# A change to a kernel

A Trainium2 kernel in raw Bass. Each change is traced through the code before it is run; then its result is given, and at the end why.

## The inputs

From the reference program:

~~~python
D_MODEL = 1024
BATCH = 1
SEQ = 256
DEPTH = 1
HEAD_DIM = 64
N_SWA_HEADS = 8
N_SWA_KV = 2
WINDOW = 128
BLOCK = 128
N_DSA_HEADS = 4
N_IDX_HEADS = 4
IDX_DIM = 64
TOPK_MAX = 256
N_MEM_HEADS = 4
MEM_LEN = 256
N_BRANCH = 3
D_FF = 4 * D_MODEL
ROPE_THETA = 10000.0
EPS = 1e-6
SWA_WIDTH = N_SWA_HEADS * HEAD_DIM
SWA_KV_WIDTH = N_SWA_KV * HEAD_DIM
DSA_WIDTH = N_DSA_HEADS * HEAD_DIM
MEM_WIDTH = N_MEM_HEADS * HEAD_DIM
IN_SPLITS = (SWA_WIDTH, SWA_KV_WIDTH, SWA_KV_WIDTH,
             DSA_WIDTH, HEAD_DIM, HEAD_DIM,
             N_IDX_HEADS * IDX_DIM, IDX_DIM, N_IDX_HEADS,
             MEM_WIDTH, N_BRANCH * D_MODEL)
D_IN = sum(IN_SPLITS)
DEPTH_2 = 2
N_A_LAYERS = DEPTH_2 // 2
N_B_LAYERS = DEPTH_2 - N_A_LAYERS
DN_ALPHA = (2.0 * DEPTH_2) ** 0.25
DN_BETA = (8.0 * DEPTH_2) ** -0.25
LN_EPS = 1e-5
FFN_DIM = int(math.ceil(8 * D_MODEL / 3 / 256)) * 256
SGU_HIDDEN = 4 * D_MODEL
SGU_HALF = SGU_HIDDEN // 2
SGU_GROUPS = 8
SGU_CHUNK = 128
N_HEADS = 16
def setup_inputs(seed=0):
    out = dict(first_inputs(seed))
    for name, value in second_inputs(seed + 1).items():
        if name != "x":
            out[name + "_2"] = value
    return out
def setup_inputs(seed=0):
    import zlib
    import numpy as np
    out = dict(_drawn_inputs(seed))
    spreads = {}
    factors = {'g_mix': 3.291,
     'b_gate': 8.0,
     'sinks': 23.624,
     'g_mem': 8.0,
     'g_mlp': 3.131,
     'g_final': 2.758,
     'rel_table_2': 4.062,
     'sgu_ln_g_2': 8.0,
     'sgu_ln_b_2': 51.02,
     'sgu_b_s_2': 4.737,
     'cmp_b1_2': 22.891}
    for name, (base, spread) in spreads.items():
        noise = np.random.default_rng([zlib.crc32(name.encode()), seed]).standard_normal(out[name].shape)
        drawn = base * np.exp(spread * noise) if base else spread * noise
        out[name] = jnp.asarray(drawn.astype(out[name].dtype))
    for name, factor in factors.items():
        out[name] = (out[name] * factor).astype(out[name].dtype)
    return out
~~~

## The kernel

This version passes the check below. Parts that the changes do not touch are left out, as marked.

~~~python
from contextlib import ExitStack
import numpy as np
import concourse.bass as bass
from concourse import mybir
F32 = mybir.dt.float32
I32 = mybir.dt.int32
BF16 = mybir.dt.bfloat16
F32R = mybir.dt.float32r
ACT = mybir.ActivationFunctionType
ALU = mybir.AluOpType
AX = mybir.AxisListType
P = 128
S = 256
NB = S // P
D = 1024
KT = D // P
HD = 64
# ... lines 18 to 48 left out
NH, NG = 16, 4
N_CMP = S // 16 - 1
CMP_KEYS = [sum(16 * n + 31 <= (b + 1) * P - 1 for n in range(N_CMP)) for b in range(NB)]
N_REL = 2 * P + P - 1
N_FFN = 4
MLP_BODY, FFN_BODY = 3, 2
V_BG, N_VEC = 0, 3
V_B1, V_PE, N_COLV = KT * N_VEC, KT * N_VEC + 4, KT * N_VEC + 4 + 32
# ... lines 57 to 96 left out
def plan_tiles():
# ... lines 98 to 102 left out
    def shared_norm(n, tiles):
        return half_norm(n, 0) + [("n", n, 1, 0), tiles[0], ("n", n, 1, 1), tiles[1]]
    def ffn(f):
        first = [("f", f, 0, t) for t in range(2)]
        rest = [(kind, f, c, t) for c in range(1, FFN_CHUNKS) for kind in ("a1", "a3") for t in range(2)]
        if f in TOK:
            return shared_norm(TOK[f], first) + rest[0:2] + [("ht", f)] + rest[2:]
        return first + rest
    def mix(steps):
        out = []
        for s in steps:
            if s[0] == "G":
                out += [("g", 2 * s[1] + s[2])]
            elif s[0] == "T":
                out += [("T", s[1], p) for p in range(4)]
        return out
    names += norm(0) + [("p", g, b) for g in range(2) for b in range(NB)]
    names += half_norm(1, 0) + [("p", 2, 0)] + half_norm(1, 1) + [("p", 2, 1), ("vec",)]
    names += [("p", 3, b) for b in range(NB)]
    names += [("mk", f) for f in range(2)] + [("mv", b) for b in range(NB)]
    names += [("g", 0)] + [("turn", i) for i in range(-(-N_TURN // 2))] + [("g", 1)]
    names += mix(MIX1)
    names += [("mw", j) for j in range(KT // 2)] + [("mg", ft) for ft in range(KT)]
    names += shared_norm(2, [("m", 0), ("m", 1)])
    names += [("ma", 2, 0), ("hm", 0), ("hm", 1), ("rel",), ("ma", 2, 1)]
    names += [("ma", c, f) for c in range(3, MLP_CHUNKS) for f in range(2)]
    names += ffn(0) + [("wst", i) for i in range(2)]
    names += shared_norm(4, [("sv", 0, b) for b in range(NB)])
    names += [("sv", g, b) for g in range(1, 4) for b in range(NB)]
    names += [("su", i) for i in range(15)] + [("mix", i) for i in range(2)] + [("su", 15)]
    names += [("mix", i) for i in range(2, 16)]
    names += ffn(1)
    names += shared_norm(6, [("kv", b) for b in range(NB)])
    names += [("kT", s, f) for s in (0, 1, 2, 4) for f in range(2)]
# ... lines 137 to 143 stand in the diff
    names += [("q", 6), ("ct", 0), ("ov", 0), ("q", 7), ("cs", 1)]
    for i in range(1, N_PAIR):
        names += probs(i) + [("ov", i)]
        if i == 2:
            names += [("ct", 1)]
    names += ffn(3) + norm(9)
    held, out, turn = [0] * 8, {}, 0
    begun = {}
    for seq, name in enumerate(names):
        if name[0] == "n" and name[1] in (3, 4, 5, 6, 8) and name[2:] == (0, 0):
            f = {n: f for f, n in TOK.items()}.get(name[1])
            tiles = {4: ("sv", 0), 6: ("kv",)}.get(name[1], ("f", f, 0))
            for tile in (name, tiles + (0,), ("n", name[1], 0, 1), tiles + (1,)):
                begun[tile], turn = turn % 4, turn + 1
        if name in SHARED_ACC:
            bank = SHARED_ACC[name]
        elif name in begun:
            bank = begun[name]
        elif name[0] == "m":
            bank = 3 * name[1]
        elif name[0] == "ma":
            bank = (2 * name[1] + name[2]) % MLP_BODY
        elif name[0:3] == ("n", 1, 1):
            bank = 6 + name[3]
        elif name[0:2] == ("p", 0):
            bank = 6 + name[2]
        elif name[0:2] == ("n", 2):
            bank = 2 + name[3]
        elif name[0] == "hm":
            bank = 3 * name[1]
        elif name[0] == "rel":
            bank = 6
        elif name[0] == "vec":
            bank = 5
        elif name == ("cr", 1):
            bank = 4
        elif name[0:2] == ("ch", 1):
# ... lines 181 to 254 left out
    at = 4 * n + 2 * b + h
    return at if at else 1
def rows_made(n, b, h):
    at = sum(3 if m in SHARED else 4 for m in range(n)) + 2 * b + h + 1
# ... lines 259 to 263 left out
def both(n, half):
    return (half, half + 2) if n < 2 else (2 * half, 2 * half + 1)
# ... lines 266 to 277 left out
def two_blocks(nc, t, out):
    ctx = ExitStack()
    with ctx:
        def sb(name, shape, dt=F32):
            return ctx.enter_context(nc.sbuf_tensor(name, shape, dt))
        def place(offset):
# ... lines 284 to 293 left out
        place(128)
# ... lines 295 to 302 left out
        place(128)
        with nc.sbuf_tensor("shared_rows", [P, 3 * MLP_BODY * 512], F32) as shared_rows:
            pass
        hid = sb("hid", [P, MLP_BODY, 512])
        hid_hi = sb("hid_hi", [P, MLP_BODY, 2, S], F32R)
        hid_lo = sb("hid_lo", [P, MLP_BODY, 2, S], F32R)
        hid_tok = hid[:, 2, :].rearrange("p (b c) -> p b c", b=NB)
        place(128)
# ... lines 311 to 316 left out
        place(192)
        split = sb("split", [P, SPLIT, 2, UNIT + SPARE], F32R)
        place(128)
# ... lines 320 to 322 left out
        colv = sb("colv", [P, N_COLV])
# ... lines 324 to 350 left out
        def take(at, *shape, of=None):
            n = int(np.prod(shape))
            a = (arena if of is None else of)[:, at[0]:at[0] + n]
            at[0] += n
            if len(shape) == 1:
                return a
            names = "abcd"[:len(shape)]
            return a.rearrange("p (%s) -> p %s" % (" ".join(names), " ".join(names)),
                               **{x: s for x, s in zip(names[:-1], shape[:-1])})
# ... lines 360 to 363 left out
        at = [0]
        memt = take(at, NB, D, of=shared_rows)
        vec_rows = take(at, D, of=shared_rows)[0:N_VEC]
        pe_rows = take(at, P, of=shared_rows)[0:32]
        b1_rows = take(at, P, of=shared_rows)[0:4]
        g_mix_rows = take(at, D, of=shared_rows)
        roped = take([0], NB, R_COLS, of=shared_rows)
        rel = [xn_flat.rearrange("p (h s) -> p h s", s=S), take([0], NH // 2, S, of=shared_rows)]
        at = [NH // 2 * S]
        pc = take(at, NB, NH, 32, of=shared_rows)
        pcT = take(at, NG, S, of=shared_rows)
        at = [2 * KT * S]
        rel_rows = take(at, NH)[0:33]
        onehot = take(at, N_REL)[0:33]
        rel_out = take(at, N_REL)
        rel_wide = take(at, P)[0:33]
        at = [2 * KT * S]
        proj = take(at, NB, C_GATE)
        qkT = take(at, N_TURN, S)
        rope_tmp = qkT[:].rearrange("p a s -> p (a s)")[:, 0:4 * NB * 10 * 32].rearrange(
            "p (x b h e) -> p x b h e", x=4, b=NB, h=10)
        gate_rest = take(at, 6, S)
        kmT = take(at, 2, S)
        vm = take(at, NB, S)
        isc = take(at, NB, S)
        maskD = take(at, NB, S)
        def gate_tile(i):
            return gate_rest[:, i, :] if i < 6 else shared_rows[:, (i - 6) * S:(i - 5) * S]
        both_hT = (hT_hi, hT_lo)
        both_two = (two[:, 0], two[:, 1])
        at = [0]
        uT = take(at, 16, S)
        vtok = take(at, NB, SGU)
        ws = vtok[:, 0, 0:GROUPS * P].rearrange("p (g s) -> p g s", g=GROUPS)
        wsT = take(at, GROUPS, P)
        sgu_g = take(at, SGU)
        sgu_b = take(at, SGU)
        bs_bc = take(at, GROUPS * P)
        at = [0]
        qT = take(at, 8, S)
        prob_late = take(at, 8, S)
        k_cmp = take(at, 2, 2, 2, S)
        k_att = take(at, 2, 2, 2, S)
        vv = take(at, 2 * NB, NG, HD)
        cx_all = take(at, 2 * 16 * NG * 16)
# ... lines 409 to 415 stand in the diff
        sc = take(at, 2, NB, 8, 16)
        cw2 = take(at, 2, 2, HD)
        nsa_g = take(at, NB, 3 * NH)
        nsa_gT = take(at, S)[0:3 * NH, :]
        rel_dram = nc.dram_tensor("rel_scratch", (NH, P, N_REL), F32, kind="Internal")
        ident = const[:, K_ID:K_ID + P]
        mask_swa = const[:, K_SWA:K_SWA + S]
        mask_causal = const[:, K_CAUSAL:K_CAUSAL + S]
        freq = const[:, K_FREQ:K_FREQ + 32]
        row_valid = const[:, K_ROW:K_ROW + 1]
        arrived = [sem(f"arrived{i}") for i in range(SLOTS)]
        half_done = sem("half_done")
        unit_used = sem("unit_used")
        hi_ready = sem("hi_ready")
        split_ready = sem("split_ready")
        hT_rounded = sem("hT_rounded")
        first_in, first_hi, first_lo = ([sem(f"first_{what}{u}") for u in range(2)] for what in ("in", "hi", "lo"))
        g_mix_in, g_mix_ready, g_mem_in = sem("g_mix_in"), sem("g_mix_ready"), sem("g_mem_in")
        g_mix_zeroed, ident_made = sem("g_mix_zeroed"), sem("ident_made")
        turned_by_dve = sem("turned_by_dve")
        tile_done = sem("tile_done")
        tile_read = [sem(f"tile_read{i}") for i in range(8)]
        x_in = [[sem("x_in00"), sem("x_in01")], [sem("x_in1")]]
        mem_in, ident_in, const_in, vec_in, rel_in, sink_ld, pos_in = (
            sem(n) for n in ("mem_in", "ident_in", "const_in", "vec_in", "rel_in", "sink_ld", "pos_in"))
        fills = sem("fills")
        gb_in = sem("gb_in")
        sgu_in = sem("sgu_in")
        cw2_in = sem("cw2_in")
        cmp_in, cmp_used = [sem(f"cmp_in{h}") for h in range(2)], sem("cmp_used")
        rel_wide_ready, rel_stored, rel_back = (
            sem("rel_wide_ready"), sem("rel_stored"), [sem(f"rel_back{i}") for i in range(2)])
        cols_ready = sem("cols_ready")
# ... lines 449 to 485 left out
        def frees(name):
            return tile_read[TILES[name][0]]
# ... lines 488 to 495 left out
        def halves(q, n):
            place = split_slot(q)
            if place == EXTRA:
                return [r.rearrange("p k s -> p (k s)")[:, 0:n] for r in both_two]
            if place == IN_ARENA:
                return [old_rows[:, part, 0:n] for part in range(2)]
            at = split_shift(q)
            return [split[:, place, part, at:at + n] for part in range(2)]
# ... lines 504 to 514 left out
        def attention(n):
            tiles = []
            if n < 2:
                for h in range(8):
# ... lines 519 to 521 left out
                    tiles.append((qkT[part, T_QS + j, n * P:(n + 1) * P], qkT[part, T_KS, 0:w], w,
                                  mask_swa[:, S - w:S], 0.125, sinks[:, h:h + 1],
                                  [proj[:, k, C_VS + kv * HD:C_VS + (kv + 1) * HD] for k in range(n + 1)],
                                  64 * (h % 2), (h // 2) * P))
            else:
                for b in range(NB):
                    for h in (0, 2, 1, 3):
# ... lines 529 to 531 left out
                        if n == 2:
                            tiles.append((qkT[part, T_QM + h // 2, qs], kmT[part, h // 2, :], S, zeros[:, :], 0.125,
                                          GONE, [vm[:, k, h * HD:(h + 1) * HD] for k in range(NB)], *o))
                        else:
                            w = P * (b + 1)
                            tiles.append((qkT[part, T_QD + h // 2, qs], qkT[part, T_KD, 0:w], w, maskD[:, b, 0:w],
                                          0.125, GONE,
                                          [proj[:, k, C_VD:C_VD + HD] for k in range(b + 1)], *o))
# ... lines 540 to 561 left out
        def _(sp):
# ... lines 563 to 567 left out
            def wide(w, c0, half, n=2 * UC):
                return up(w, c0, n)[:, half * 4:half * 4 + 4, :]
# ... lines 570 to 603 left out
            def load(name):
# ... lines 605 to 613 left out
                if from_two_places(name):
                    pair, half = wide_pair(name)
                    for j, (w, c0) in enumerate(pair):
                        sp.dma_start(ring[:, u % SLOTS, :].rearrange("p (k c) -> p k c", k=4)[:, :, j * UC:(j + 1) * UC],
                                     wide(w, c0, half, UC)).then_inc(arrived[u % SLOTS], 16)
# ... lines 619 to 718 left out
        def _(pe):
            owed = [0]
            def mm(o, lhsT, rhs, start, stop):
                ins = pe.matmul(o, lhsT, rhs, start=start, stop=stop)
                return ins
# ... lines 724 to 742 left out
            def up_T_split(o, unit, c0, n, norm=None, act=both_hT):
                for k in range(KT):
                    if norm is not None:
                        normed(norm, NB - 1, k)
                    for w, a, start, stop in passes(k, KT - 1):
                        ins = mm(o, unit[w][:, k, c0:c0 + n], two_streams(act[a][:, k, :]), start, stop)
# ... lines 749 to 751 left out
            def up_T_parts(o, unit, c0):
                for k in range(KT):
                    ins = mm(o[:, :], unit[0][:, k, c0:c0 + P],
# ... lines 755 to 757 left out
                for k in range(KT):
                    ins = mm(o[:, 0:S], unit[1][:, k, c0:c0 + P], two_streams(hT_hi[:, k, :]), False, k == KT - 1)
                return ins
            def up_tok_split(o, unit, n, b, act=both_hT):
                for k in range(KT):
                    for w, a, start, stop in passes(k, KT - 1):
                        ins = mm(o, act[a][:, k, b * P:(b + 1) * P], two_streams(unit[w][:, k, 0:n]), start,
# ... lines 765 to 768 left out
            def branch(o, unit, k0, ks, cols, at):
                for k in range(ks):
                    for w, a, start, stop in passes(k, ks - 1):
                        ins = mm(o, unit[w][:, k0 + k, cols], two_streams(both_two[a][:, at + k, :]), start,
# ... lines 773 to 775 left out
            def down_half(unit, act, b, opens=False):
                for k in range(2):
                    for w, a, start, _ in passes(k, 1):
                        for h in range(2):
                            ins = mm(acc[b * 2 + h][:, :], act(a, k)[:, b * P:(b + 1) * P],
# ... lines 781 to 787 left out
            def down_last(before, last, n):
                units = [before]
                def add(u, b, h, ks=range(2)):
                    unit, act = units[u]
                    for k in ks:
                        for w, a, _, stop in passes(k, 1):
                            ins = mm(acc[b * 2 + h][:, :], act(a, k)[:, b * P:(b + 1) * P],
# ... lines 795 to 808 left out
                if n in SHARED:
                    unit, act = units[1]
                    for j, (k, w, a) in enumerate((k, w, a) for k in range(2) for w, a in ((0, 0), (0, 1), (1, 0))):
                        if j == 2:
                            turn_rows(n, 0, 0)
                        ins = mm(acc[3][:, :], act(a, k)[:, P:2 * P], two_streams(unit[w][:, k, 512:1024]), False, j == 5)
# ... lines 815 to 821 left out
            def wide_products(o, name, half, b, w, a, ks=range(4), stop=False):
                unit = parts(name, 4)
                for k in ks:
                    start = (half, k, w, a) == (0, 0, 0, 0)
                    ins = mm(o[:, :], both_hT[a][:, 4 * half + k, b * P:(b + 1) * P], two_streams(unit[w][:, k, :]),
# ... lines 827 to 893 left out
            def keep_warm(n):
                nil = zeros[:, :].bitcast(BF16)
                for _ in range(n):
                    settle(mm(acc[2][:, :], nil[:, 0:P], nil[:, 0:512], True, True))
# ... lines 898 to 900 left out
            def spread_gain():
# ... lines 902 to 904 left out
                for h in range(2):
                    settle(mm(acc[h][:, :], one_row[used], g_mix_rows[used, h * 512:(h + 1) * 512], True, True
# ... lines 907 to 971 left out
            place = open_tile(("vec",))
            for k in range(KT):
                settle(turn(place[:, k * N_VEC:(k + 1) * N_VEC], vec_rows[:, k * P:(k + 1) * P], N_VEC))
            turn(place[:, V_B1:V_B1 + 4], b1_rows, 4)
            turn(place[:, V_PE:V_PE + 32], pe_rows, 32).then_inc(tile_done, 1)
            have(("proj", WIDE_PROJ))
            for b in range(NB):
                n = C_GATE - WIDE_PROJ * UC
                place = open_tile(("p", 3, b))
                up_tok_split(place[:, 0:n], parts(("proj", WIDE_PROJ), KT), n, b).then_inc(tile_done, 1)
# ... lines 982 to 1018 left out
            def index_scores(half):
                tiles = [open_pair(("I", 2 * half + a)) for a in range(2)]
                for b in range(NB):
                    w = P * (b + 1)
                    for a in range(2):
                        part = slice(64 * a, 64 * a + 64)
                        ins = mm(tiles[a][:, b * S:b * S + w], qkT[part, T_QI + half, b * P:(b + 1) * P],
# ... lines 1026 to 1030 left out
            def score_pairs(n, half):
                tiles = attention(n)
                pairs = both(n, half)
                o = [open_pair((n, p)) for p in pairs]
                for a in range(2):
                    for p, bank in zip(pairs, o):
                        q, k, w = tiles[2 * p + a][:3]
                        ins = mm(bank[:, a * S:a * S + w], q, k, True, True)
# ... lines 1039 to 1055 left out
            def values(n, pairs):
# ... lines 1057 to 1065 left out
                for p, a, k in order:
                    _, _, w, _, _, _, v, part, col = tiles[2 * p + a]
                    last = k == w // P - 1
                    ins = mm(o_bank[part:part + 64, col:col + P], v[k], probT[:, (4 * n + p) % 4, a, k, :], k == 0, last)
# ... lines 1070 to 1074 left out
            def batch(step):
# ... lines 1076 to 1082 left out
                else:
                    for half in range(2):
                        values(n, both(n, half))
# ... lines 1086 to 1117 left out
            def mlp(n):
                def turn_hidden(c):
# ... lines 1120 to 1122 left out
                    for ft in range(2):
                        for b in range(NB):
                            ins = turn(o[:, ft * S + b * P:ft * S + (b + 1) * P],
                                       hid[:, c, b * S + ft * P:b * S + (ft + 1) * P])
# ... lines 1127 to 1160 left out
                mm(o[:, 0:N_REL], rel_wide, onehot, True, True).then_inc(tile_done, 1)
# ... lines 1162 to 1178 left out
            def ffn(f, between=None):
# ... lines 1180 to 1216 left out
                def chunk(c):
# ... lines 1218 to 1225 left out
                    if c == 0 and f not in TOK:
                        for m in range(2):
                            tile_copied(pe, ("ch", 1, m))
# ... lines 1229 to 1274 left out
            def mix(ft):
                g = ft // 2
                o = open_tile(("mix", ft))
                for b in range(NB):
                    ins = mm(o[:, b * P:(b + 1) * P], vtok[:, b, ft * P:(ft + 1) * P], wsT[:, g, :], True, True)
# ... lines 1280 to 1309 left out
                for f in range(2):
                    up_T_split(tiles[f][:, 0:S], parts(("kv", s), KT), f * P, P).then_inc(tile_done, 1)
                owed[0] += 1
            def compress(s):
                o = open_tile(("cr", s))
                pe.wait_ge(cx_ready, s + 1)
                for h in range(2):
                    pe.wait_ge(cmp_in[h], 16 * (s + 1))
                    for j in range(8):
                        part = slice(64 * (j % 2), 64 * (j % 2) + 64)
                        ins = mm(o[part, 0:S], cx[:, s, 8 * h + j].rearrange("p g i -> p (g i)"), cmp_w[h][:, j, :],
                                 h == 0 and j < 2, h == 1 and j >= 6)
                        if j < 7:
                            settle(ins)
                    ins.then_inc(tile_done if h else cmp_used, 1)
            def turn_compressed(s):
                tile_copied(pe, ("cr", s))
                for m in range(2):
                    o = open_tile(("ch", s, m))
                    for half in range(2):
                        ins = mm(o[:, 0:HD], hid_tok[:, s, m * P:(m + 1) * P], ident[:, 64 * half:64 * half + 64],
                                 half == 0, half == 1)
                    ins.then_inc(tile_done, 1)
            compress(0)
            def compression(step):
                if step == 1:
                    compress(1)
                else:
                    turn_compressed(step // 2)
            ffn(2, compression)
            pe.wait_ge(cw2_in, 32)
            for m in range(2):
                tile_copied(pe, ("ch", 0, m))
            o = open_tile(("ck",))
# ... lines 1344 to 1367 stand in the diff
            firsts = {}
            def first_queries(j, passes, h):
                _, unit, n = places[j]
                for w, a in passes:
                    for k in range(4 * h, 4 * h + 4):
                        ins = mm(firsts[j][0:n, 0:S], unit[w][:, k, 0:n], two_streams(both_hT[a][:, k, :]),
                                 (w, a, k) == (0, 0, 0), (w, a, k) == (0, 1, KT - 1))
                        if (w, a, k) == (0, 0, 0):
                            settle(ins)
                return ins
            for j in range(2):
                firsts[j] = open_tile(places[j][0])
            by_high, by_low = ((0, 0), (1, 0)), ((0, 1),)
            for b in range(NB):
                pe.wait_ge(hT_rounded, rounded_rows(7, b, 0))
            first_queries(0, by_high, 0)
            first_queries(1, by_high[0:1], 0)
            turn_rows(7, 1, 1)
            first_queries(1, by_high[1:2], 0)
            for b in range(NB):
                tile_copied(pe, ("n", 7, b, 0))
            for j in range(2):
                first_queries(j, by_low, 0)
            for b in range(NB):
                pe.wait_ge(hT_rounded, rounded_rows(7, b, 1))
            for j in range(2):
                first_queries(j, by_high, 1)
            for b in range(NB):
                tile_copied(pe, ("n", 7, b, 1))
            first_queries(0, by_low, 1).then_inc(tile_done, 1)
            owed[0] += 1
            first_queries(1, by_low, 1).then_inc(tile_done, 1)
            def queries(i):
                have(("q", i // 2))
# ... lines 1402 to 1411 left out
            def pair_scores(i, b):
                if b == 0:
                    tile_copied(pe, ("q", i))
                for br in range(2):
                    for hh in range(2):
# ... lines 1417 to 1420 left out
                        ins = mm(pair_bank(i, p)[:, br * S:br * S + w], qT[part, i, b * P:(b + 1) * P],
# ... lines 1422 to 1426 left out
            def compressed_scores(c):
# ... lines 1428 to 1430 left out
                for b in range(NB):
                    for i in range(4):
                        ins = mm(o[:, b * P + i * 32:b * P + (i + 1) * 32], qT[:, 4 * c + i, b * P:(b + 1) * P],
# ... lines 1434 to 1455 left out
            def pair_values(i):
# ... lines 1457 to 1462 left out
                for hh in range(2):
                    r = (2 * i + hh) % 4
                    settle(mm(heads[hh], vc[:, g, r * HD:(r + 1) * HD], pcT[:, g, :], True, False))
                for br in range(2):
                    for hh in range(2):
                        mm(heads[hh][:, P:S], vv[:, br * NB + 1, g, :], probT[:, 2 + hh, br, 1, :], False, False)
                for br in range(2):
                    for hh in range(2):
                        ins = mm(heads[hh], vv[:, br * NB, g, :], probT[:, hh:4:2, br, 0, :], False, br == 1)
# ... lines 1472 to 1478 left out
            for name in (("kT", 2, 1), ("kT", 4, 1), ("kv", 1), ("ck",), ("cv",)):
# ... lines 1480 to 1526 left out
        def _(act):
# ... lines 1528 to 1544 left out
            def deviation(n, b):
                act.wait_ge(var_ready, NB * n + b + 1)
                src = msq[:, b:b + 1] if n < 4 else mv[:, b, 1:2]
                act.activation(sd[:, b:b + 1], src, ACT.Sqrt,
                               bias=eps[:, 0:1] if n < 4 else eps[:, 1:2]).then_inc(sd_ready, 1)
# ... lines 1550 to 1557 left out
            def scale_second_half(n):
# ... lines 1559 to 1566 left out
                act.activation(dst, src, ACT.Identity, bias=shift[:, 0:1], scale=rstd[:, 0:1]).then_inc(rows_scaled, 1)
# ... lines 1568 to 1581 left out
            def copy_tile(name, dst, cols=S):
                o = tile_ready(act, name)
                act.activation(dst, o[:, 0:cols], ACT.Copy).then_inc(frees(name), 1)
            def copy_streams(name, dst, cols=S, scale=1.0):
                o = tile_ready(act, name)
                act.activation(in_order(dst), from_streams(o[:, 0:cols]), ACT.Copy, scale=scale).then_inc(frees(name), 1)
# ... lines 1588 to 1645 left out
            def gate(i, f):
# ... lines 1647 to 1649 left out
                act.activation(in_order(gate_tile(f)), from_streams(o[:, 0:S]), ACT.Tanh, scale=0.5,
                               bias=colv[:, row:row + 1]).then_inc(frees(("g", f)), 1)
# ... lines 1652 to 1658 left out
            def exps(n):
# ... lines 1660 to 1663 left out
                for k, tile in enumerate(attention(n)):
# ... lines 1665 to 1667 left out
                    ins = act.activation(s, s, ACT.Exp, bias=neg_max[:, m, k:k + 1], accum_out=row_sum[:, m, k:k + 1])
# ... lines 1669 to 1677 left out
            def copy_probs(n):
                tiles = attention(n)
                for p in range(4):
# ... lines 1681 to 1686 left out
                    act.activation(dst, src, ACT.Copy).then_inc(frees(("T", n, p)), 1)
# ... lines 1688 to 1813 left out
            def gelu_v(g, b):
                o = tile_ready(act, ("sv", g, b))
                act.activation(in_order(vtok[:, b, g * 2 * UC:(g + 1) * 2 * UC]), from_streams(o[:, :]),
                               ACT.Gelu).then_inc(frees(("sv", g, b)), 1)
            shared_norm(4, mixer[2], ACT.Gelu, lambda: gelu_v(0, 0))
# ... lines 1819 to 1826 left out
            for i in range(8):
                for f in range(2):
                    o = tile_ready(act, ("su", 2 * i + f))
                    act.activation(in_order(uT[:, 2 * i + f, :]), from_streams(o[:, 0:S]), ACT.Gelu).then_inc(frees(("su", 2 * i + f)), 1)
                round_unit(mixer[i + 11])
                if i == 1:
                    for b in range(NB):
                        act.wait_ge(sgu_var, b + 1)
                        act.activation(sd[:, b:b + 1], mv[:, b, 1:2], ACT.Sqrt, bias=eps[:, 1:2]).then_inc(sgu_sd, 1)
            for i in range(3, 7):
                round_unit(("so", i))
            round_unit(("w1", 1, 0))
            round_unit(("so", 7))
            round_unit(("w3", 1, 0))
            shared_norm(5, ("w1", 1, 1), ACT.Silu)
            ffn(1, (("kv", 3), ("kv", 5)))
            def copy_values(b):
                o = tile_ready(act, ("kv", b))
                rows = vv.rearrange("p (t b) g d -> p t b (g d)", t=2)[:, :, b, :]
                act.activation(rows, from_streams(o[:, :]), ACT.Copy).then_inc(frees(("kv", b)), 1)
            shared_norm(6, ("kv", 0), None, lambda: copy_values(0))
            round_unit(("kv", 1))
            copy_values(1)
            round_unit(("kv", 2))
            key_slot = {0: 0, 1: 1, 2: 2, 4: 3}
            for s in KV_ORDER[2:]:
                for f in range(2):
                    copy_streams(("kT", s, f), keys(key_slot[s], 0)[:, f, :])
                tile_copied(act, ("kT", s, 1))
                for half in range(2):
                    act.dma_start(keys(key_slot[s], 1)[64 * (1 - half):64 * (1 - half) + 64],
                                  keys(key_slot[s], 0)[64 * half:64 * half + 64]).then_inc(k_swapped[key_slot[s]], 16)
                if s == 0:
                    round_unit(("kv", 4))
                if s == 2:
                    round_unit(("w1", 2, 0))
            act.wait_ge(fills, 4)
# ... lines 1864 to 1872 stand in the diff
            copy_raw(0)
            round_unit(("w3", 2, 0))
            def compression(step):
                if step == 1:
                    copy_raw(1)
                else:
                    compressed(step // 2)
            ffn(2, (("qg", 0), ("q", 0)), compression)
            def copy_compressed():
                o = tile_ready(act, ("ck",))
                for half in range(2):
                    part = slice(64 * half, 64 * half + 64)
                    ins = act.activation(kcT[part, :, half, :],
                                         o[part, 0:P].rearrange("p (g i) -> p g i", g=NG)[:, :, 0:16], ACT.Copy)
                ins.then_inc(frees(("ck",)), 1)
            load_table(ACT.Sqrt)
            deviation(7, 0)
            scale_second_half(7)
            round_turned(7, 0, (0,))
            round_unit(("q", 1))
            deviation(7, 1)
            copy_compressed()
            round_turned(7, 0, (1,))
            for h in range(2):
                round_turned(7, 1, (h,))
            o = tile_ready(act, ("cv",))
            for r in range(4):
                part = slice(32 * r, 32 * r + 32)
                ins = act.activation(vc[part, :, r * HD:(r + 1) * HD], o[part, 0:S].rearrange("p (g d) -> p g d", g=NG),
                                     ACT.Copy)
            ins.then_inc(frees(("cv",)), 1)
            o = tile_ready(act, ("qg",))
            act.activation(in_order(nsa_gT), from_streams(o[0:3 * NH, 0:S]), ACT.Tanh, scale=0.5).then_inc(frees(("qg",)), 1)
            def queries(i):
                copy_streams(("q", i), qT[:, i, :], scale=HD ** -0.5)
            def pair_exps(i, pairs=range(4)):
                m = i % PROBS
                for p in pairs:
                    act.wait_ge(score_taken, 4 * i + p + 1)
                    for k in (2 * p, 2 * p + 1):
                        s = prob[pair_place(i)][:, k, 0:P * (p // 2 + 1)]
                        ins = act.activation(s, s, ACT.Exp, bias=neg_max[:, m, k:k + 1], scale=-1.0,
# ... lines 1915 to 1917 left out
            def pair_probs(i):
                for p in range(4):
                    o = tile_ready(act, ("pt", i, p))
                    w = P * (p // 2 + 1)
                    act.activation(probT[:, p].rearrange("p a k q -> p a (k q)")[:, :, 0:w],
                                   o[:, :].rearrange("p (a s) -> p a s", a=2)[:, :, 0:w],
                                   ACT.Copy).then_inc(frees(("pt", i, p)), 1)
            def compressed_exps(c):
                act.wait_ge(cscore_ready, c + 1)
                v = sc[:, c].rearrange("p b h i -> p (b h) i")[:, :, 0:N_CMP]
                act.activation(v, v, ACT.Exp).then_inc(cexp_ready, 1)
            def compressed_probs(c):
                o = tile_ready(act, ("ct", c))
                act.activation(pcT[:, 2 * c:2 * c + 2, :].rearrange("p g q -> p (g q)"), o[:, :],
                               ACT.Copy).then_inc(frees(("ct", c)), 1)
# ... lines 1933 to 1991 left out
            act.activation(r, r, ACT.Identity, bias=last_shift[:, 0:1], scale=rstd[:, 0:1]).then_inc(last_centred, 1)
# ... lines 1993 to 1996 left out
            for q in (2, 3):
                r = resid[:, 1, q * 256:(q + 1) * 256]
                act.activation(r, r, ACT.Identity, bias=minus_mean[:, 0:1]).then_inc(last_centred, 1)
# ... lines 2000 to 2002 left out
        def _(dve):
# ... lines 2004 to 2111 left out
            def low_turned(n, b, h):
# ... lines 2113 to 2118 left out
                place = (slice(None), slice(4 * h, 4 * h + 4), slice(b * P, (b + 1) * P))
                hi, lo = (two[:, 0], two[:, 1]) if n == 1 else (hT_hi, hT_lo)
                dve.tensor_tensor(lo[place], o[:, :].rearrange("p (k s) -> p k s", k=4),
                                  hi[place].bitcast(F32), ALU.subtract).then_inc(frees(name), 1)
# ... lines 2123 to 2176 left out
            dve.tensor_copy(colv[:], o[:, 0:N_COLV]).then_inc(frees(("vec",)), 1)
            tile_copied(dve, ("vec",))
            half_bias = colv[:, 0:KT * N_VEC]
# ... lines 2180 to 2183 left out
            def rope(c0, nh, places):
                v = proj[:, :, c0:c0 + nh * HD].rearrange("p b (h e) -> p b h e", e=HD)
# ... lines 2186 to 2192 left out
                for half, (a, b, op) in enumerate(((0, 1, ALU.subtract), (2, 3, ALU.add))):
                    for h0, n, dst in places:
                        ins = dve.tensor_tensor(dst[:, :, :, half * 32:half * 32 + 32], tmp[a][:, :, h0:h0 + n, :],
                                                tmp[b][:, :, h0:h0 + n, :], op)
                return ins
            def heads(tile, n):
                return roped[:, :, tile * P:tile * P + n * HD].rearrange("p b (h e) -> p b h e", e=HD)
# ... lines 2200 to 2213 left out
            link(dve.tensor_scalar(wsc[:], proj[:, :, C_WI:C_WI + N_IDX], N_IDX ** -0.5 * HD ** -0.5, None, ALU.mult))
# ... lines 2215 to 2242 left out
            def maxima(n, half):
                m = prob_place(n)
                if half == 0 and prob_held(n) is not None:
                    dve.wait_ge(tile_done, TILES[("T", prob_held(n), 3)][2] + 1)
                tiles = attention(n)
                for p in both(n, half):
# ... lines 2249 to 2257 left out
                if half == 0 and n != 3:
                    return
                dve.wait_ge(score_read[pair % 3], pair // 3 + 1)
                made = slice(4 * half, 4 * half + 4) if n == 3 else slice(0, 8)
# ... lines 2262 to 2333 left out
            for j in range(KT // 2):
                o = tile_ready(dve, ("mw", j))
                gated_branch(2 * j, o[:, 0:S])
                gated_branch(2 * j + 1, o[:, S:2 * S]).then_inc(frees(("mw", j)), 1)
# ... lines 2338 to 2340 left out
            for ft in range(KT):
# ... lines 2342 to 2345 left out
                dve.sem_inc(frees(("mg", ft)), 1)
# ... lines 2347 to 2363 left out
            def mlp():
                first = ("mu", 1)
                def hidden(c, i=None):
# ... lines 2367 to 2376 left out
                    dve.scalar_tensor_tensor(out=hid[:, x, :], in0=act_out[:, x, :], scalar=0.0, in1=act_out[:, x, :],
                                             op0=ALU.max, op1=ALU.mult).then_inc(hid_made, 1)
                    dve.wait_ge(hid_made, t0 + (c + 1 - 2))
                    split_hidden(t0 + (c + 1 - 2), (hid[:, x, :], hid_hi[:, x], hid_lo[:, x])).then_inc(hid_ready, 1)
                def last_hidden():
# ... lines 2382 to 2384 left out
                    for f in range(2):
# ... lines 2386 to 2388 left out
                        add_parts(act_out[:, x, part], bank).then_inc(frees(name), 1)
                        tile_copied(dve, name)
                        dve.scalar_tensor_tensor(out=hid[:, x, part], in0=act_out[:, x, part], scalar=0.0,
                                                 in1=act_out[:, x, part], op0=ALU.max, op1=ALU.mult).then_inc(hid_made, 1)
                        dve.wait_ge(hid_made, c - 1 + f)
                        ins = split_hidden(c - 1 + f, (hid[:, x, part], hid_hi[:, x, f], hid_lo[:, x, f]))
                    ins.then_inc(hid_ready, 1)
                def by_tokens(b):
# ... lines 2397 to 2399 left out
                    dve.tensor_tensor(hid[:, 0:2, b * S:(b + 1) * S], from_streams(act_out[:, bank, :]),
                                      from_streams(banks[bank][:, :]), ALU.mult).then_inc(frees(name), 1)
                def low_hidden(c):
                    o = tile_ready(dve, ("hm", c))
                    dve.wait_ge(ht_rounded, c + 1)
                    dve.tensor_tensor(hid_lo[:, c].rearrange("p f s -> p (f s)"), o[:, :],
                                      hid_hi[:, c].rearrange("p f s -> p (f s)").bitcast(F32),
                                      ALU.subtract).then_inc(frees(("hm", c)), 1)
# ... lines 2408 to 2420 left out
                dve.tensor_copy(rel_out, o[:, 0:N_REL]).then_inc(frees(("rel",)), 1)
# ... lines 2422 to 2438 left out
            def ffn(f, following):
# ... lines 2440 to 2449 left out
                def low_hidden():
                    o = tile_ready(dve, ("ht", f))
                    dve.wait_ge(ht_rounded, 2 + sorted(TOK).index(f) + 1)
                    dve.tensor_tensor(hid_lo[:, 0].rearrange("p f s -> p (f s)"), o[:, :],
                                      hid_hi[:, 0].rearrange("p f s -> p (f s)").bitcast(F32),
                                      ALU.subtract).then_inc(frees(("ht", f)), 1)
# ... lines 2456 to 2482 left out
                def hidden(c, ft, i=None):
# ... lines 2484 to 2489 left out
                    raw = hid[:, ft, 0:S]
# ... lines 2491 to 2495 left out
                def first_hidden(ft):
# ... lines 2497 to 2500 left out
                    raw = hid[:, ft, 0:S]
# ... lines 2502 to 2587 left out
            def gated(i):
                if i >= MLP_BODY:
                    dve.wait_ge(unit_used, UNITS[("so", i - MLP_BODY)] + 1)
                for ft in (2 * i, 2 * i + 1):
                    tile_copied(dve, ("su", ft))
                    o = tile_ready(dve, ("mix", ft))
                    raw = hid[:, ft % 2, 0:S]
                    bias = bs_bc[:, ft // 2 * P:(ft // 2 + 1) * P].unsqueeze(1).to_broadcast([P, NB, P])
                    dve.tensor_tensor(raw.rearrange("p (b s) -> p b s", s=P), o[:, 0:S].rearrange("p (b s) -> p b s", s=P),
                                      bias, ALU.add).then_inc(frees(("mix", ft)), 1)
# ... lines 2598 to 2620 left out
            for s in range(2):
                tile_copied(dve, ("kT", s, 1))
                dve.wait_ge(k_swapped[s], 32)
                for g in range(NG):
                    for odd in range(2):
# ... lines 2626 to 2628 left out
                        pe_col = colv[part, V_PE + 16 * s:V_PE + 16 * s + 16].unsqueeze(2).to_broadcast([64, 16, N_CMP])
                        for half in range(2):
                            ins = dve.tensor_tensor(cx[part, s, 8 * half:8 * half + 8, g, 0:N_CMP],
                                                    rows[:, :, half:half + N_CMP], pe_col[:, 8 * half:8 * half + 8, :],
# ... lines 2633 to 2663 left out
            def compressed_maxima(c):
# ... lines 2665 to 2671 left out
                ins.then_inc(frees(("cs", c)), 1)
                tile_copied(dve, ("cs", c))
                v = sc[:, c].rearrange("p b h i -> p (b h) i")[:, :, 0:N_CMP]
                link(dve.tensor_reduce(cmax[:], v, AX.X, ALU.max))
                dve.tensor_tensor(v, v, cmax[:].unsqueeze(2).to_broadcast([P, NH, N_CMP]),
                                  ALU.subtract).then_inc(cscore_ready, 1)
            def compressed_weights(c):
                dve.wait_ge(cexp_ready, c + 1)
                v = sc[:, c].rearrange("p b h i -> p (b h) i")[:, :, 0:N_CMP]
# ... lines 2681 to 2686 left out
                for b in range(NB):
                    ins = dve.tensor_tensor(pc[:, b, 8 * c:8 * c + 8, 0:N_CMP], sc[:, c, b, :, 0:N_CMP],
                                            r[:, b].unsqueeze(2).to_broadcast([P, 8, N_CMP]), ALU.mult)
# ... lines 2690 to 2702 left out
            def low_attended(i):
                dve.wait_ge(attended_rounded, i + 1)
                o = tile_ready(dve, ("ov", i))
                dve.tensor_tensor(hT_lo[:, i, :], o[:, 0:S], hT_hi[:, i, :].bitcast(F32),
                                  ALU.subtract).then_inc(frees(("ov", i)), 1)
# ... lines 2708 to 2720 left out
            dve.tensor_scalar(nsa_g.rearrange("p b c -> p (b c)"), o[:, 0:NB * 3 * NH], 1.0, 0.5,
                              ALU.add, ALU.mult).then_inc(frees(("qt",)), 1)
# ... lines 2723 to 2790 left out
        def _(pool):
# ... lines 2792 to 2845 left out
            rest_of_low(("mu", 1))
            second_half(2)
            load_rows(3)
            tile_copied(pool, ("rel",))
            copies = NH // REL_PARTS
            rows = rel_dram.ap().rearrange("h (r i) n -> (h r) i n", r=P // NH)
            for j in range(REL_PARTS):
                pool.wait_ge(hid_ready, j + 3)
                pool.dma_start(rows[:, j * copies:(j + 1) * copies, :],
                               rel_out.unsqueeze(1).to_broadcast([P, copies, N_REL])).then_inc(rel_stored, 16)
            def chunk_of_first(c):
                pool.wait_ge(hid_ready, MLP_CHUNKS + c)
            rest_of_low(("w3", 0, 0))
            second_half(3)
            chunk_of_first(2)
            load_rows(4)
            chunk_of_first(3)
            pool.wait_ge(rel_stored, 16 * REL_PARTS)
            pool.dma_start(rel[0], bass.AP(rel_dram, P - 1, [[N_REL - 1, P], [P * N_REL, NH // 2], [1, S]])
                           ).then_inc(rel_back[0], 16)
            chunk_of_first(4)
            pool.dma_start(ws, t["sgu_w_s_2"][0].rearrange("g p s -> p g s")).then_inc(sgu_in, 16)
            chunk_of_first(5)
            pool.dma_start(sgu_g, t["sgu_ln_g_2"][0].partition_broadcast(P)).then_inc(sgu_in, 16)
            chunk_of_first(6)
            pool.dma_start(sgu_b, t["sgu_ln_b_2"][0].partition_broadcast(P)).then_inc(sgu_in, 16)
            chunk_of_first(7)
            pool.dma_start(bs_bc, t["sgu_b_s_2"][0].rearrange("g p -> (g p)").partition_broadcast(P)).then_inc(sgu_in, 16)
            pool.wait_ge(sgu_in, 16 * 4)
            pool.affine_select(out=ws, in_=ws, compare_op=ALU.is_ge, fill=0.0, base=0,
                               pattern=[[0, GROUPS], [-1, P]], channel_multiplier=1).then_inc(ws_ready, 1)
            second_half(4)
            load_rows(5)
            second_half(5)
# ... lines 2880 to 2886 stand in the diff
            pool.memset(cx, 0.0).then_inc(fills, 1)
            rest_of_low(("kv", KV_ORDER[1]))
            second_half(6)
            load_rows(7)
            second_half(7)
            load_rows(8)
            pool.memset(pc, 0.0).then_inc(fills, 1)
            pool.dma_start(rel[1], bass.AP(rel_dram, P - 1 + NH // 2 * P * N_REL,
                                           [[N_REL - 1, P], [P * N_REL, NH // 2], [1, S]])).then_inc(rel_back[1], 16)
            rest_of_low(("w3", 3, 0))
            second_half(8)
            load_rows(9)
            pool.wait_ge(gb_in, gain_loads(9))
            pool.wait_ge(last_centred, 1)
            r = resid[:, 0, 0:512]
            pool.tensor_tensor(r, r, gain_bc[:, 0:512], ALU.mult).then_inc(gained, 1)
            pool.wait_ge(gained, 1)
            pool.tensor_tensor(r, r, bias_bc[:, 0:512], ALU.add).then_inc(out_ready[0][0], 1)
            for q in (2, 3):
                pool.wait_ge(last_centred, q)
                r = resid[:, 1, q * 256:(q + 1) * 256]
                pool.tensor_tensor(r, r, gain_bc[:, q * 256:(q + 1) * 256], ALU.mult).then_inc(gained, 1)
NAMES = ["x", "mem", "positions", "g_mix", "w_in", "b_gate", "sinks", "g_mem", "w_mem_kv", "w_proj_swa",
         "w_proj_dsa", "w_proj_mem", "w_out", "g_mlp", "w_mlp_in", "w_mlp_out", "g_final", "rel_table_2",
         "ln_g_2", "ln_b_2", "ffn_w1_2", "ffn_w3_2", "ffn_w2_2", "sgu_w_in_2", "sgu_ln_g_2", "sgu_ln_b_2",
         "sgu_w_s_2", "sgu_b_s_2", "sgu_w_out_2", "kv_w_2", "cmp_pe_2", "cmp_w1_2", "cmp_b1_2", "cmp_w2_2",
         "nsa_w_qg_2", "nsa_w_o_2"]
def shape_constants():
    q, k = np.arange(P)[:, None], np.arange(P)[None, :]
    consts = np.zeros((P, N_CONST), np.float32)
    consts[:, K_ID:K_ID + P] = np.eye(P)
    diag = np.where(k <= q, 0.0, NEG)
    consts[:, K_SWA:K_SWA + P] = np.where(k > q, 0.0, NEG)
    consts[:, K_SWA + P:K_SWA + S] = diag
    consts[:, K_CAUSAL + P:K_CAUSAL + S] = diag
    half = np.arange(32, dtype=np.float32)
    consts[:, K_FREQ:K_FREQ + 32] = np.power(np.float32(10000.0), -half / np.float32(32))
# ... lines 2924 to 2946 left out
~~~

## The check

Each version is built for the chip and then run in the instruction-level simulator with its race detector on. The run must end, and the outputs must be finite and agree with the reference within bounds. A version can fail by a data race, a semaphore race, a deadlock, NaN or inf, wrong values, a read of memory that it has not written, or a refusal by the build. The simulator fills memory that was never written with NaN and refuses most reads of bytes that still belong to an earlier tile.

## Change 1, to the kernel above

~~~diff
--- before.py
+++ after.py
@@ -137,7 +137,7 @@
     third = ffn(2)
     names += [("cr", 0)] + [("ch", 0, m) for m in range(2)] + third[0:2]
     names += [("cr", 1)] + third[2:4] + [("ch", 1, m) for m in range(2)] + third[4:]
-    names += [("n", 7, 0, 0), ("ck",), ("n", 7, 0, 1), ("n", 7, 1, 0), ("cv",), ("n", 7, 1, 1)]
+    names += [("n", 7, 0, 0), ("ck",), ("n", 7, 0, 1), ("cv",), ("n", 7, 1, 0), ("n", 7, 1, 1)]
     def probs(i):
         return [("pt", i, p) for p in range(4)]
     names += [("qg",)] + [("q", i) for i in range(4)] + [("q", 4), ("qt",), ("q", 5), ("cs", 0)] + probs(0)
@@ -409,7 +409,9 @@
         cx = cx_all.rearrange("p (s j g i) -> p s j g i", s=2, j=16, g=NG)
         prob = [cx_all.rearrange("p (k s) -> p k s", k=8), k_cmp.rearrange("p a b c s -> p (a b c) s"), prob_late,
                 xn_flat.rearrange("p (k s) -> p k s", k=8)]
-        hidc = take(at, 2, 2, NG, 32)
+        hid_keys_values = take(at, 6, NG, 32)
+        hidc = hid_keys_values[:, 0:2]
+        hid_twice = hid_keys_values[:, 2:6].rearrange("p a g i -> p (a g i)").rearrange("p (m g c) -> p m g c", m=2, g=NG)
         kcT = take(at, NG, 2, 16)
         cmp_w = [a.rearrange("p a s -> p (a s)").rearrange("p (k c) -> p k c", k=KT) for a in (qT, prob_late)]
         vc = take(at, NG, 4 * HD)
@@ -1344,24 +1346,22 @@
             for half in range(2):
                 for m in range(2):
                     ins = mm(o[half * 64:half * 64 + 64, 0:P], cw2[:, 0, m, :],
-                             hidc[:, 0, m].rearrange("p g i -> p (g i)"), m == 0, m == 1)
+                             hidc[:, m].rearrange("p g i -> p (g i)"), m == 0, m == 1)
                     settle(ins)
             ins.then_inc(tile_done, 1)
             for m in range(2):
                 tile_copied(pe, ("ch", 1, m))
             o = open_tile(("cv",))
-            def compressed_values(rs):
-                for r in rs:
-                    for g in range(NG):
-                        for m in range(2):
-                            ins = mm(o[32 * r:32 * r + 32, g * HD:(g + 1) * HD], hidc[:, 1, m, g, :], cw2[:, 1, m, :],
-                                     m == 0, m == 1)
+            def compressed_values(half):
+                for g in range(NG):
+                    for m in range(2):
+                        ins = mm(o[64 * half:64 * half + 64, g * HD:(g + 1) * HD], hid_twice[:, m, g, :], cw2[:, 1, m, :],
+                                 m == 0, m == 1)
                 return ins
-            compressed_values(range(0, 2))
+            compressed_values(0)
             turn_rows(7, 0, 1)
-            compressed_values(range(2, 3))
+            compressed_values(1).then_inc(tile_done, 1)
             turn_rows(7, 1, 0)
-            compressed_values(range(3, 4)).then_inc(tile_done, 1)
             have(("qg", 0))
             have(("q", 0))
             places = [(("qg",), parts(("qg", 0), KT), 3 * NH), (("q", 0), parts(("q", 0), KT), P)]
@@ -1864,9 +1864,15 @@
             def compressed(s):
                 for m in range(2):
                     o = tile_ready(act, ("ch", s, m))
-                    act.activation(hidc[:, s, m, :, 0:N_CMP], o[:, 0:HD].rearrange("p (g i) -> p g i", g=NG)[:, :, 0:N_CMP],
-                                   ACT.Gelu, bias=colv[:, V_B1 + 2 * s + m:V_B1 + 2 * s + m + 1]).then_inc(
-                                       frees(("ch", s, m)), 1)
+                    hid = o[:, 0:HD].rearrange("p (g i) -> p g i", g=NG)[:, :, 0:N_CMP]
+                    if s == 0:
+                        places = [hidc[:, m, :, 0:N_CMP]]
+                    else:
+                        places = [hid_twice[:, m, :, 32 * r:32 * r + N_CMP] for r in range(2)]
+                    for place in places:
+                        ins = act.activation(place, hid, ACT.Gelu,
+                                             bias=colv[:, V_B1 + 2 * s + m:V_B1 + 2 * s + m + 1])
+                    ins.then_inc(frees(("ch", s, m)), 1)
             def copy_raw(s):
                 o = tile_ready(act, ("cr", s))
                 act.activation(hid_tok[:, s, :], o[:, 0:S], ACT.Copy).then_inc(frees(("cr", s)), 1)
@@ -2880,7 +2886,7 @@
             load_rows(6)
             for s in range(2):
                 pool.dma_start(cw2[:, s], t["cmp_w2_2"][s].rearrange("(m p) d -> p m d", p=P)).then_inc(cw2_in, 16)
-            pool.memset(hidc, 0.0)
+            pool.memset(hid_keys_values, 0.0)
             pool.memset(sc, NEG)
             pool.memset(vc, 0.0)
             pool.memset(kcT, 0.0).then_inc(fills, 1)
~~~

### Trace

1. The hunks in order.
 - Plan: `("cv",)` moves ahead of `("n", 7, 1, 0)`. This alters `tile_done` indices and possibly the PSUM banks of these tiles and later ones.
 - Arena: `hidc` [2,2,NG,32] becomes `hid_keys_values` [6,NG,32] with two views. `kcT`, `vc`, `sc`, `cw2`, `nsa_g` and `nsa_gT` shift by 256 floats.
 - PE: `ck` reads `hidc[:, m]`. `cv` is made in two passes of 64 output partitions instead of four of 32, and its increment moves before `turn_rows(7, 1, 0)`.
 - ScalarE: `compressed(s)` writes once for s=0 and twice for s=1.
 - Pool: the memset covers the whole new buffer.

2. Plan against PE order. The new list reads n700, ck, n701, cv, n710, n711. After ck's `ins.then_inc(tile_done, 1)`, PE runs `compressed_values(0)`, `turn_rows(7, 0, 1)`, `compressed_values(1).then_inc(tile_done, 1)`, `turn_rows(7, 1, 0)`, and `turn_rows(7, 1, 1)` only later. Completions are therefore n701, cv, n710, n711, which equals the list. The old order had cv's increment after `turn_rows(7, 1, 0)`, also matching its list. Counts stay true for every reader that takes its index from `TILES`.

3. Does the arena still hold the third layout? In floats: qT 2048, prob_late 2048, k_cmp 2048, k_att 2048, vv 1024 and cx_all 2048 make 11264. Then hid_keys_values adds 768 (12032), kcT 128 (12160), vc 1024 (13184), sc 512 (13696), cw2 256 (13952), nsa_g 96 (14048) and nsa_gT 256 (14304). The SGU layout in the same arena is uT 4096, vtok 2·2048, wsT 1024, sgu_g 2048, sgu_b 2048 and bs_bc 1024, which is 14336. An arena that holds that holds 14304 floats; at least 32 floats remain.

4. Do the shifted buffers reach something still alive? sgu_b lies at 11264..13312 and bs_bc at 13312..14336. The new sc at 13184..13696 and cw2 at 13696..13952 overlie their ends. The last reader of bs_bc is DVE's `gated`, which feeds the `so` products. Pool issues the cw2 DMA and the memsets after `second_half(5)` and `load_rows(6)`, in the fifth norm, whose rows are the SGU output. The bodies of those helpers are left out, but that norm follows every use of bs_bc in the data flow. nsa_gT at 14048..14304 is written at `("qg",)`, far later. The position of `old_rows` is left out, so its overlap with the shifted tail cannot be checked here.

5. The views. `hid_keys_values[:, 2:6]` is 4·4·32 = 512 contiguous floats per partition, regrouped as m=2, g=4, c=64 (2·4·64 = 512). `hidc = hid_keys_values[:, 0:2]` has shape [P,2,NG,32]; `hidc[:, m].rearrange("p g i -> p (g i)")` is 128 wide, as ck's product needs. The two views are disjoint: floats 0..255 and 256..767.

6. Activation trips. For s=0, m=0, the destination is [P,4,15] and so is the source `[:, :, 0:N_CMP]`, with N_CMP = 15. For s=1, m=0, r=0 fills columns 0..14 of each 64-wide group and r=1 fills columns 32..46. At m=1 the same columns are filled in the second half. Columns 15..31 and 47..63 keep the memset's zeros. The local name `hid` hides the SBUF buffer only inside `compressed`, which does not use that buffer; `copy_raw` uses `hid_tok`. `ins` is always bound, because `places` is never empty.

7. Can PE see only one of the two copies? Only the second activation increments `frees(("ch", 1, m))`, and PE waits `tile_copied(pe, ("ch", 1, m))` for both m before `open_tile(("cv",))`. The Trainium skill's PSUM page calls the ScalarE queue strict FIFO, and the two activations read the same bank on one engine. The first write precedes the second, whose completion carries the count. One increment per tile is kept, so the bank's read count does not drift.

8. Are the zeros ordered? `pool.memset(hid_keys_values, 0.0)` comes before `pool.memset(kcT, 0.0).then_inc(fills, 1)`, and ScalarE has `act.wait_ge(fills, 4)` before its first compression step. Each Pool core takes its own share of partitions in order, and by the Trainium skill's GPSIMD page an instruction completes only when all eight cores are done. The kcT count therefore covers the earlier memset, and PE's reads follow through ScalarE's tile count.

9. The products. For half=0, g=0, lhsT `hid_twice[:, m, 0, :]` is [128,64], rhs `cw2[:, 1, m, :]` is [128,64], and the output is partitions 0..63, columns 0..63. For g=3 the columns are 192..255. Half=1 starts at partition 64, columns again 0..255. Output row 32r+i of each half equals the old row for r mod 2, and the old four rows held the same data. ScalarE's copy of `o[32*r:32*r+32]` for r=0..3 finds every row written, zero rows included. Operands are legal: K=128, M=64, N=64, output base 0 or 64.

10. Does a `start` destroy another group? The Trainium skill's PSUM page says that the first matmul of a group clears the written bits of the whole bank in the quadrants it covers, not the data. Each (half, g) group runs m=0 then m=1 with no other group between them, so no open sum is cut. The transposes of `turn_rows(7, 0, 1)` fall between the halves, in another live tile's bank and after half 0 is closed.

11. Could the reorder deadlock through a bank? ScalarE reads cv only after `round_turned(7, 1, (h,))` for h=0,1, so after n711. PE turns n711 only after opening `("qg",)` and `("q", 0)`. If q0's bank were cv's, PE would wait on cv's reader, which waits on n711: a cycle. The generic bank rule is left out. Under a four-bank turn, cv, n710, n711, qg, q0 would put q0 four places after cv and hang; under eight banks the next user is q4, harmless.

12. Evidence on that rule. Under a four-bank turn the passing version would put q0 in n710's bank, so `open_tile` for q0 would already require n710 to be copied. Yet PE then waits `hT_rounded` for (7,b,0), runs `first_queries(0, by_high, 0)`, and only afterwards does `tile_copied(pe, ("n", 7, b, 0))`. That separate wait would have no purpose for n710. The code thus points to more banks or fixed ones here, since the eight tiles n700 to q0 fit eight banks. This is an inference, not a proof.

13. Neighbouring waits. `pe.wait_ge(cw2_in, 32)` still stands before ck and cv. cv's tile opens before `turn_rows(7, 0, 1)` as before. n710's turn now merely follows a closed tile. No wait was removed.

14. Weighing. Values, shapes, fills and counts agree, and the space fits with at least 32 floats to spare. The riskiest new access is PE's read of both copies in `hid_twice`, closed by `tile_copied(pe, ("ch", 1, m))` after the second activation. The remaining risk is the unseen bank rule, where q0 after cv could give a deadlock, followed by the unseen place of `old_rows`. The forecast is that the version passes.

Verdict before the run: it passes the check (chance of passing: 77 in 100).

### Result

The version passed the check. It also gave the right result on a Trainium2 chip.

## Why change 1 passed

A near version failed with a data race:

~~~text
PsumBankConflict: PSUM bank conflict (core 0): PE WRITE(bank6) and the earlier Activation READ(bank6) both use PSUM bank 6, partitions 0-31, and nothing orders them: the earlier instruction is Activation instruction #509 and engine PE is only synchronized with Activation instructions through #505.
Prior Instruction I-9036 : ACT Activation wait:S[tile_done]>=323 out=[dt.float32r@hT_set+128:[[4096, 128], [256, 4], [1, 128]]] in=[dt.float32@bank6_set:[[512, 128], [1, 512]], 0, 1, 0] func=ActivationFunctionType.Copy  update:S[hT_rounded]++1
[cut]
~~~

From that version to this one:

~~~diff
--- before.py
+++ after.py
@@ -138,5 +138,5 @@
     names += [("cr", 0)] + [("ch", 0, m) for m in range(2)] + third[0:2]
     names += [("cr", 1)] + third[2:4] + [("ch", 1, m) for m in range(2)] + third[4:]
-    names += [("n", 7, 0, 0), ("ck",), ("n", 7, 0, 1), ("n", 7, 1, 0), ("cv",), ("n", 7, 1, 1)]
+    names += [("n", 7, 0, 0), ("ck",), ("n", 7, 0, 1), ("cv",), ("n", 7, 1, 0), ("n", 7, 1, 1)]
     def probs(i):
         return [("pt", i, p) for p in range(4)]
~~~

The rule comes from the code: a tile's entry in `names` fixes the `tile_done` count that its reader waits for, so the list must match the order in which PE closes tiles. The edit could most easily have broken here.

PE now closes cv at `compressed_values(1).then_inc(tile_done, 1)` before `turn_rows(7, 1, 0)`. The new list has `("cv",), ("n", 7, 1, 0)` in that same order. In the passing kernel before the edit, `compressed_values(range(3, 4)).then_inc(tile_done, 1)` came after that turn and the list agreed.

The near version keeps the old list with the new PE order. Its blamed ScalarE copy writes `hT_set+128` with pattern `[256, 4], [1, 128]`: block 1, the first four k-tiles, which is the rounding of `("n", 7, 1, 0)`. Its wait, `S[tile_done]>=323`, is then met by cv's increment, one tile early, so it reads bank 6 with nothing ordering it against a PE write there. The message's end is cut, so that write is likely the turn of `("n", 7, 1, 0)`. The near version's effect on a chip is not run.

The trace in hindsight. Step 2 decided it: it lists PE's completions as n701, cv, n710, n711, matches them to the new list and notes that the old pair matched too. No step that the forecast rests on is false. Step 4 is loose where it says that sc and cw2 overlie the ends of sgu_b and bs_bc: by its own numbers sc covers the end of sgu_b and the start of bs_bc, and cw2 lies inside bs_bc. The space sums of step 3 recount to 14304 and 14336 floats.

Step 14 names the two copies in `hid_twice` as the riskiest access; the near version's failure points to the list order of step 2 instead.

Steps 4, 11 and 12 rested on left-out lines: the Pool helpers, `old_rows` and the bank rule. The passing run settles that q0 does not wait on cv in a cycle and that the simulator met no clash in the shifted buffers; the one chip run gave the right result.

To carry over. When an increment on a shared completion semaphore moves past another tile's in the issuing engine's code, check that the table from which readers take their counts lists the tiles in the new completion order.
